# A change to a kernel

A Trainium2 kernel in raw Bass. Each change is traced through the code before it is run; then its result is given, and at the end why.

## The inputs

From the reference program:

~~~python
D_MODEL = 1024
BATCH = 1
SEQ = 256
DEPTH = 1
MIX_WIDTH = D_MODEL
DN_HEADS = 4
DN_HEAD_DIM = MIX_WIDTH // 2 // DN_HEADS
DN_WIDTH = DN_HEADS * DN_HEAD_DIM
CONV_WIDTH = 4
CHUNK = 64
POOL_WINDOWS = (2, 4, 8, 16)
POOL_GROUPS = len(POOL_WINDOWS)
POOL_WIDTH = MIX_WIDTH - DN_WIDTH
POOL_GROUP_DIM = POOL_WIDTH // POOL_GROUPS
IN_WIDTH = 4 * DN_WIDTH + 2 * DN_HEADS + POOL_WIDTH
PEER_HEADS = 8
N_KEYS = 128
N_EXPERTS = N_KEYS * N_KEYS
PEER_QUERY_DIM = 256
PEER_HALF = PEER_QUERY_DIM // 2
PEER_TOPK = 16
PEER_TOKEN_BLOCK = 128
EPS = 1e-6
PLE_DIM = 256
MOBA_HEADS = 8
MOBA_HEAD_DIM = D_MODEL // 16
MOBA_WIDTH = MOBA_HEADS * MOBA_HEAD_DIM
MOBA_BLOCK = 256
MOBA_TOPK = 3
MOBA_Q_CHUNK = 64
RET_HEADS = 4
RET_HEAD_DIM = D_MODEL // 8
RET_WIDTH = RET_HEADS * RET_HEAD_DIM
RET_CHUNK = 256
MIX_WIDTH_2 = MOBA_WIDTH + RET_WIDTH
IN_PROJ_WIDTH = 3 * MOBA_WIDTH + 4 * RET_WIDTH
SEQ_PAD_MULTIPLE = 256
D_FF = 2816
CONV_WIDTH_2 = 3
RMS_EPS = 1e-6
GN_EPS = 1e-5
def setup_inputs(seed=0):
    out = dict(first_inputs(seed))
    for name, value in second_inputs(seed + 1).items():
        if name != "x":
            out[name + "_2"] = value
    return out
def setup_inputs(seed=0):
    import zlib
    import numpy as np
    out = dict(_drawn_inputs(seed))
    spreads = {}
    factors = {'dn_norm_w': 3.133,
     'attn_norm_2': 3.216,
     'ret_norm_2': 7.194,
     'ffn_norm_2': 11.895,
     'conv_b_2': 31.267,
     'ple_norm_2': 200.0,
     'final_norm_2': 23.887,
     'p_2': 8.0,
     'w_ple_2': 8.0,
     'w_ple_gate_2': 8.0}
    for name, (base, spread) in spreads.items():
        noise = np.random.default_rng([zlib.crc32(name.encode()), seed]).standard_normal(out[name].shape)
        drawn = base * np.exp(spread * noise) if base else spread * noise
        out[name] = __import__('jax').numpy.asarray(drawn.astype(out[name].dtype))
    for name, factor in factors.items():
        out[name] = (out[name] * factor).astype(out[name].dtype)
    return out
~~~

## The kernel

This version passes the check below. Parts that the changes do not touch are left out, as marked.

~~~python
import concourse.bass as bass
from concourse import mybir
from contextlib import ExitStack
import numpy as np
F32 = mybir.dt.float32
F32R = mybir.dt.float32r
BF16 = mybir.dt.bfloat16
U32 = mybir.dt.uint32
ALU = mybir.AluOpType
ACT = mybir.ActivationFunctionType
AX = mybir.AxisListType
P = 128
T = 256
TB = T // P
D = 1024
KT = D // P
TW = KT * P
DH = 4
NI = TB * DH
PG = 4
NH = 8
TOPK = 16
NEG = -3.0e38
EPS = 1e-6
MH, MD = 8, 64
# ... lines 26 to 37 stand in the diff
N_PROJ1 = 20
W_OUT1 = W_PROJ1 + N_PROJ1
W_QUERY = W_OUT1 + KT
N_QUERY = 2 * NH
W_EXP = W_QUERY + N_QUERY
N_EXP = P
W_UP = W_EXP + N_EXP
W_V2 = W_UP + N_EXP
W_QK2 = W_V2 + KT
N_QK2 = 8
W_RET2 = W_QK2 + N_QK2
N_RET2 = 12
W_OUT2 = W_RET2 + N_RET2
W_FF = W_OUT2 + KT
W_PLE = W_FF + 3 * FF
W_PLEG = W_PLE + 2
N_TILES = W_PLEG + KT
RING = 4
LEAD = 3
assert N_TILES % 4 == 0
# ... lines 58 to 67 left out
out_done dve_step ones_ready w_hi w_lo w_used raw0 raw1 x_sq ssq norm_ms norm_sqrt norm_h src_hi operand
# ... lines 69 to 71 left out
cv_exp zero_ok zeroed count_in pick scat gd0 gd1 idxT idxT_sb gate_parts oh_eq oh1 g_ps g_mul gelu p_hi p_split s_ps s_max s_exp
s_norm pt_ps pt_sb ao_ps ao_sb v_sb rs_ps rs_sb ro_ps rxc r_sq r_ms r_sqrt mix_ret evac2 rg_done ff_conv
ff_gelu ff_mul ff_hi ff_split ple_gate ple_hi ple_op ple_add""".split()
def program(nc, x_t, vecs, wts, c1, gate_w, rows, w_pool, keys, c2, ple_t, out):
    ctx = ExitStack()
    with ctx:
# ... lines 78 to 80 left out
        def place(name, shape, dt=F32, at=None):
            size = int(np.prod(shape)) * (2 if dt == BF16 else 4)
            size = -(-size // 32) * 32
            if at is None:
                at, top[0] = top[0], top[0] + size
            else:
                at[0], at = at[0] + size, at[0]
            return nc.alloc_sbuf_tensor_at(name, [P] + list(shape), dt, offset=at)
        raw = place("raw", [2, 2 * TW])
# ... lines 90 to 93 left out
        ident = place("ident", [P])
# ... lines 95 to 103 left out
        aux = [small]
        v16 = place("v16", [TB, 2, TOPK], at=aux)
        i16 = place("i16", [TB, 2, TOPK], U32, at=aux)
        i16f = place("i16f", [TB, 2, TOPK], at=aux)
        b = list(aux)
        cand = place("cand", [TB, TOPK * TOPK], at=aux)
        eq = place("eq", [TB, TOPK, TOPK], at=b)
        cv = place("cv", [2, TB, TOPK], at=aux)
        ci = place("ci", [TB, TOPK], U32, at=aux)
        cj = place("cj", [2, TB, TOPK], U32, at=aux)
        cf = place("cf", [2, TB, TOPK], at=aux)
        key = place("key", [2, TB, NH, TOPK], at=aux)
        gsum = place("gsum", [3, TB], at=aux)
        count = place("count", [P + TB], at=aux)
        assert aux[0] <= small + 4 * KT * T
        aux = [small + 4 * KT * T]
        gate = place("gate", [TB, NH, TOPK], at=aux)
# ... lines 121 to 134 stand in the diff
        gd = place("gd", [2, 4, T], at=aux)
        assert aux[0] <= small + 4 * KT * T
        arena = top[0]
        ea = place("ea", [N_EXP, T])
        end = top[0]
        assert end <= nc.sbuf_usable_end, end
        a = [arena]
        h32 = place("h32", [KT, T], at=a)
        sq = place("sq", [KT, T], at=a)
        rstd = place("rstd", [TB], at=a)
        rms = place("rms", [TB], at=a)
        common = a[0]
        cst = place("cst", [11 * P + PG * T], at=a)
        U1 = cst[:, 0:P]
        CL = cst[:, P:2 * P]
# ... lines 150 to 190 left out
        assert a[0] <= end, a[0] - end
        col = {}
        c = 0
        for n, w in (("ba", 16), ("beta", 8), ("nbeta", 8), ("t1", 8), ("t2", 8), ("e", 8), ("l", 8), ("ea", 4),
# ... lines 195 to 200 left out
        kk = place("kk", [2 * NH, P], at=a)
        assert a[0] <= arena + 4 * T * N_EXP // 2
        sc_at = N_EXP - 4 * NH // 2
        a = [arena + 4 * T * sc_at]
        sc = place("sc", [TB, 2 * NH, P], at=a)
        assert a[0] <= end
# ... lines 207 to 232 left out
        assert a[0] <= end
        dense = nc.dram_tensor("gates_dense", (N_EXP * P * T, 1), F32).ap()
        ps = ctx.enter_context(nc.psum_tensor("ps", [P, 8, 512], F32))
        flat = ps[:, :, :].rearrange("p b n -> p (b n)")
        def bank(b0, n, base=0):
            return flat[:, b0 * 512 + base:b0 * 512 + base + n]
        def vcol(name, j=0):
            return vec[:, CV[name] + j:CV[name] + j + 1]
        def b3(ap, n):
            return ap.unsqueeze(2).to_broadcast([P, ap.shape[1], n])
        def m3(ap, n):
            return ap.unsqueeze(1).to_broadcast([P, n, ap.shape[1]])
        block = ctx.enter_context(nc.Block())
        def raw_tile(half, k):
            return raw[:, half, k * TW:(k + 1) * TW]
        @block.sync
        def _(sp):
            sp.dma_start(x[:, :, :], x_t).then_inc(s["x_in"], 16)
            sp.dma_start(vec[:, :], vecs).then_inc(s["vec_in"], 16)
# ... lines 252 to 263 stand in the diff
            sp.wait_ge(s["out_done"], 64)
        @block.gpsimd
        def _(pl):
            pl.dma_start(ident[:, :], c1[:, 11 * P + PG * T:12 * P + PG * T]).then_inc(s["ident_in"], 16)
            pl.dma_start(gw[:, :, :], gate_w).then_inc(s["gate_w_in"], 16)
            pl.dma_start(row[:, :], rows.partition_broadcast(P)).then_inc(s["row_in"], 16)
            pl.dma_start(cst[:, :], c1[:, 0:11 * P + PG * T]).then_inc(s["c1_in"], 16)
            pl.dma_start(wp[:, :, :], w_pool).then_inc(s["wpool_in"], 16)
            blank = pf[:, :, :].rearrange("p a t -> p (a t)")
            nc.gpsimd.memset(blank, 0.0).then_inc(s["zero_ok"], 1)
            pl.wait_ge(s["zero_ok"], 1)
            rows_ = dense.rearrange("(p a b) o -> p a (b o)", p=P, b=2 * T)
            n_rows = rows_.shape[1] // 4
            for part in range(4):
                pl.wait_ge(s["evac"], 4 * part + 2)
                pl.dma_start(rows_[:, part * n_rows:(part + 1) * n_rows, :], m3(blank, n_rows)).then_inc(s["zeroed"], 16)
            pl.wait_ge(s["operand"], 8)
            pl.dma_start(kk[:, :, :], keys).then_inc(s["keys_in"], 16)
            pl.wait_ge(s["seeded"], 1)
# ... lines 283 to 304 stand in the diff
        def split_hi(act, u, j, quad=None):
            if quad is None:
                if u >= N_TILES:
                    return
                act.wait_ge((s["raw0"], s["raw1"])[j // 2], 16 * (u // 4 + 1))
                if u >= RING:
                    act.wait_ge(s["w_used"], u - RING + 1)
            else:
                act.wait_ge((s["raw0"], s["raw1"])[j // 2], quad * 16 + 16)
                act.wait_ge(s["w_used"], quad * 4 + (j - RING + 1))
            nc.scalar.activation(whi[:, j, :], raw_tile(j // 2, j % 2), ACT.Copy).then_inc(s["w_hi"], 1)
        def split_lo(dve, u, j, quad=None):
            if quad is None:
                if u >= N_TILES:
                    return
                dve.wait_ge(s["w_hi"], u + 1)
                if u >= RING:
                    dve.wait_ge(s["w_used"], u - RING + 1)
            else:
                dve.wait_ge(s["w_hi"], quad * 4 + (j + 1))
                dve.wait_ge(s["w_used"], quad * 4 + (j - RING + 1))
            nc.vector.tensor_tensor(wlo[:, j, :], raw_tile(j // 2, j % 2), whi[:, j, :].bitcast(F32),
                                    ALU.subtract).then_inc(s["w_lo"], 1)
        def products(out_ap, wh, wl, xh, xl, first, last):
            nc.tensor.matmul(out_ap, wh, xh, start=first, stop=False, skip_group_check=True)
            nc.tensor.matmul(out_ap, wh, xl, start=False, stop=False, skip_group_check=True)
            return nc.tensor.matmul(out_ap, wl, xh, start=False, stop=last, skip_group_check=True)
        def w_k(j, k):
            return whi[:, j, k * P:(k + 1) * P], wlo[:, j, k * P:(k + 1) * P]
        def gemm_tile(pe, j, dst, content=None):
            for n in range(KT):
                if content is not None and n % 2 == 0:
# ... lines 337 to 352 left out
        USED_BEFORE = [0, W_OUT1, W_QUERY, W_V2, W_OUT2, W_FF, W_PLE]
        def x_quarter(i, q):
            return [(s["x_in"], 16), (s["evac"], W_OUT1 + 2 * q + 2), (s["w_used"], W_V2), (s["norm_h"], 12 + q + 1),
# ... lines 356 to 366 left out
        def norm_act(act, i, first=0):
# ... lines 368 to 370 left out
            for q in range(first, 4):
                squares(act, i, q)
            norm_root(act, i)
            if i == 0:
                split_hi(act, 0, 0)
            if NORM_OP[i] is not None:
# ... lines 377 to 386 left out
        def square_sum(pe, i):
            pe.wait_ge(s["sq_sum"], i + 1)
            for tb in range(TB):
                m = nc.tensor.matmul(bank(NORM_BANK[i], 1, base=tb), sq[:, 0, tb * P:(tb + 1) * P], ones[:, 0:1],
                                     start=True, stop=True)
            m.then_inc(s["ssq"], 1)
        def norm_row(pe, i):
# ... lines 394 to 396 left out
            for tb in range(TB):
                m = along_row(bank(NORM_BANK[i] + 1, P, base=tb * P), rms[:, tb:tb + 1])
# ... lines 399 to 404 left out
        def along_row(dst, col_):
            return nc.tensor.matmul(dst, col_.to_broadcast([P, P]), ident[:, :], start=True, stop=True)
        def norm_dve(dve, ch, i, first=1):
# ... lines 408 to 410 left out
            for q in range(first, 4):
# ... lines 412 to 426 left out
            if i == 0:
                split_lo(dve, 0, 0)
# ... lines 429 to 433 left out
            for q in range(4):
# ... lines 435 to 438 left out
                if NORM_OP[i] is not None and q:
                    operand_dve(dve, NORM_OP[i], h32, q - 1)
            if NORM_OP[i] is not None:
                operand_dve(dve, NORM_OP[i], h32, 3)
        def operand_act(act, n, src, q):
# ... lines 444 to 447 left out
            nc.scalar.activation(pair(ahi, q), pair(src, q), ACT.Copy).then_inc(s["src_hi"], 1)
# ... lines 449 to 457 left out
        def _(pe):
            tm = nc.tensor.matmul
            norm_pe(pe, 0)
            for u in range(N_PROJ1):
                pe.wait_ge(s["w_lo"], u + 1)
# ... lines 463 to 498 left out
                if u == 14:
# ... lines 500 to 505 left out
                    for n in range(TB):
                        for h in range(DH):
                            m = nc.tensor.transpose(i4(2)[:, n * DH + h, :], qkv[:, h, n * P:(n + 1) * P], ident[:, :])
# ... lines 509 to 516 left out
                if u == 17:
                    pe.wait_ge(s["An_ready"], 1)
                    for i in range(NI):
                        m = nc.tensor.transpose(i4(4)[:, i, :], An[:, i, :], ident[:, :])
                    m.then_inc(s["AnT"], 1)
                if u == 18:
                    pe.wait_ge(s["attn_ready"], 1)
                    pe.wait_ge(s["silu_done"], 3)
                    for n in range(TB):
                        for h in range(DH):
                            m = nc.tensor.transpose(i4(6)[:, n * DH + h, :], qkv[:, 2 * DH + h, n * P:(n + 1) * P],
                                                    ident[:, :])
# ... lines 529 to 562 left out
            def pooling(*groups):
                for g in groups:
                    m = tm(bank(0, T, base=g * T), wp[:, g, :], pa[:, g, PAD:], start=True, stop=True)
# ... lines 566 to 575 left out
            for h in range(DH):
                tm(bank(6, P, base=h * T), Wv[:, h, :], attnT[:, h, :], start=True, stop=True)
            pe.wait_ge(s["vn_sb"], 1)
            for h in range(DH):
                o = bank(6, P, base=h * T + P)
# ... lines 581 to 584 left out
            for h in range(DH):
                if h % 2 == 0:
                    pe.wait_ge(s["o_sq"], h // 2 + 1)
                for n in range(TB):
                    m = tm(bank(2, 1, base=h * TB + n), sq[:, h, n * P:(n + 1) * P], ones[:, 0:1],
# ... lines 590 to 592 left out
            for i in range(NI):
                m = along_row(bank(4, P, base=i * P), col["o_r"][:, i:i + 1])
                if i % 4 == 3:
                    m.then_inc(s["o_bc"], 1)
            for n in range(KT):
                pe.wait_ge(s["w_lo"], W_OUT1 + n + 1)
# ... lines 599 to 601 left out
            def seed(*banks):
                for b0 in banks:
                    m = tm(bank(4 + b0, 512), ident[:, :], x[:, 2 * b0:2 * b0 + 2, :],
# ... lines 605 to 612 left out
            def scores(slot, key):
                for tb in range(TB):
                    m = tm(bank(2 + slot % 2, P, base=tb * P), qs[:, slot, tb * P:(tb + 1) * P], key,
                           start=True, stop=True)
                m.then_inc(s["sc_ps"], 1)
            for j in range(4):
                pe.wait_ge(s["w_lo"], W_QUERY + j + 1)
# ... lines 620 to 626 left out
            with pe.Fori(1, N_QUERY // 4) as i:
                for j in range(4):
                    pe.wait_ge(s["w_lo"], i * 4 + (W_QUERY + j + 1))
# ... lines 630 to 633 left out
                    scores((j - 1) % 4, kk[:, bass.ds(i * 4 + (j - 1), 1), :].rearrange("p a n -> p (a n)"))
            pe.wait_ge(s["evac"], W_EXP)
            pe.wait_ge(s["scores"], N_QUERY - 2)
            scores(3, kk[:, N_QUERY - 1, :])
            def hidden(j, r):
                gemm_tile(pe, j, bank(r, T))
            for n in range(4):
                pe.wait_ge(s["w_lo"], W_EXP + n + 1)
                if n >= 2:
                    pe.wait_ge(s["gelu"], n - 1)
                hidden(n, n % 2)
            with pe.Fori(1, CHOSEN_AT // 4) as i:
                for n in range(4):
                    pe.wait_ge(s["w_lo"], i * 4 + (W_EXP + n + 1))
                    pe.wait_ge(s["gelu"], i * 4 + (n - 1))
                    hidden(n, n % 2)
            for n in range(CHOSEN_AT, GROUPS_AT):
                pe.wait_ge(s["w_lo"], W_EXP + n + 1)
                pe.wait_ge(s["gelu"], n - 1)
                hidden(n % 4, n % 2)
# ... lines 654 to 662 stand in the diff
                    for part in range(3):
                        m = tm(bank(2 + j, SPLIT, base=t * SPLIT), oh2[:, j, :, t], oh1[:, j, part, :, t],
                               start=part == 0, stop=part == 2)
# ... lines 666 to 685 stand in the diff
                m.then_inc(s["w_used"], 1)
            with pe.Fori(0, N_EXP // 4) as i:
                for n in range(4):
                    pe.wait_ge(s["w_lo"], i * 4 + (W_UP + n + 1))
                    pe.wait_ge(s["p_split"], i * 4 + (n + 1))
                    add_outer(n, phi[:, n % 2, :], plo[:, n % 2, :])
            pe.wait_ge(s["gelu"], N_EXP)
            for k in range(KT):
                u = W_V2 + k
                pe.wait_ge(s["w_lo"], u + 1)
                if k % 2 == 0:
                    pe.wait_ge(s["operand"], 4 * 3 + k // 2 + 1)
                j = u % 4
                for tb in range(TB):
                    for half in range(2):
                        m = products(bank(2 * tb + half, 512), ahi[:, k, tb * P:(tb + 1) * P],
                                     alo[:, k, tb * P:(tb + 1) * P], whi[:, j, half * 512:(half + 1) * 512],
# ... lines 703 to 709 left out
            for n in range(N_QK2):
                pe.wait_ge(s["w_lo"], W_QK2 + n + 1)
# ... lines 712 to 720 left out
            def att_scores(h):
# ... lines 722 to 726 left out
                tm(bank(2 + h % 2, T, base=P), qk2[rows_, jt, P:T], qk2[rows_, 4 + jt, 0:T], start=True, stop=True)\
                    .then_inc(s["s_ps"], 1)
            def att_transposed(h):
# ... lines 730 to 732 left out
                for q in range(3):
                    m = nc.tensor.transpose(bank(4 + h % 2, P, base=q * P), pr[:, h % 2, q * P:(q + 1) * P],
                                            ident[:, :])
                m.then_inc(s["pt_ps"], 1)
            def att_out(h):
# ... lines 738 to 742 left out
                vh = lambda tb: vv[:, tb, h * MD:(h + 1) * MD]
# ... lines 744 to 746 left out
            def ret_scores(r):
# ... lines 748 to 752 left out
                tm(bank(2 + r % 2, P, base=T), qk2[:, 12 + r, P:T], qk2[:, 8 + r, P:T], start=True, stop=True)\
                    .then_inc(s["rs_ps"], 1)
            att_scores(0)
            for n in range(N_RET2):
                if n + 1 < MH:
                    att_scores(n + 1)
                pe.wait_ge(s["w_lo"], W_RET2 + n + 1)
# ... lines 760 to 768 left out
            for r in range(RH):
                pe.wait_ge(s["rs_sb"], r + 1)
                vr = lambda tb: vv[:, tb, 512 + r * P:512 + (r + 1) * P]
                o = lambda tb: bank(0, P, base=(r * TB + tb) * P)
# ... lines 773 to 778 left out
            for k in range(KT):
                pe.wait_ge(s["w_lo"], W_OUT2 + k + 1)
                pe.wait_ge(s["operand"], 4 * 4 + k // 2 + 1)
                add_outer(k % RING, ahi[:, k, :], alo[:, k, :])
                if k == 0:
                    pe.wait_ge(s["r_norm"], 1)
                    for i in range(RH * TB):
                        m = nc.tensor.transpose(bank(2, P, base=i * P), ro[:, i, :], ident[:, :])
# ... lines 787 to 789 left out
            for f in range(FF):
                u = W_FF + (3 * f - 1 if f else 0)
                v = f % 2
                for n in range(2):
                    pe.wait_ge(s["w_lo"], u + n + 1)
# ... lines 795 to 799 left out
                if f:
                    pe.wait_ge(s["w_lo"], u + 3)
                    pe.wait_ge(s["ff_split"], f)
                    add_outer((u + 2) % 4, phi[:, (f - 1) % 2, :], plo[:, (f - 1) % 2, :])
            pe.wait_ge(s["w_lo"], W_PLE)
            pe.wait_ge(s["ff_split"], FF)
            add_outer((W_PLE - 1) % 4, phi[:, (FF - 1) % 2, :], plo[:, (FF - 1) % 2, :])
            def embedding(i):
                pe.wait_ge(s["w_lo"], W_PLE + i + 1)
                for n in range(4):
                    for k in range(2):
                        m = products(bank(4 + 2 * i, T, base=n * T), *w_k((W_PLE + i) % 4, 2 * n + k),
# ... lines 812 to 819 left out
            for n in range(KT):
                u = W_PLEG + n
                pe.wait_ge(s["w_lo"], u + 1)
# ... lines 823 to 827 left out
        def _(act):
            A = nc.scalar.activation
            norm_act(act, 0)
            for u in range(1, LEAD):
                split_hi(act, u, u % 4)
            def hi_for(u):
                split_hi(act, u + LEAD, (u + LEAD) % 4)
            act.wait_ge(s["gate_w_in"], 16)
            A(gw_hi[:, :, :], gw[:, :, :], ACT.Copy).then_inc(s["gw_hi"], 1)
            for u in range(N_PROJ1):
                hi_for(u)
                act.wait_ge(s["w_used"], u + 1)
                if u < 12:
                    A(qkv[:, u, :], bank(u % 2, T), ACT.Copy, scale=vcol("conv", 3 * 12 + u))
                    A(qraw[:, u, 3:], bank(u % 2, T), ACT.Copy).then_inc(s["evac"], 1)
                elif u < 16:
                    A(zs[:, u - 12, :], bank(u % 2, T), ACT.Silu).then_inc(s["evac"], 1)
                else:
                    A(pp[:, u - 16, PAD:], bank(u % 2, T), ACT.Copy).then_inc(s["evac"], 1)
                if u == 3:
# ... lines 848 to 853 left out
                    A(col["ea"], row[:, 4:8], ACT.Exp).then_inc(s["gate_ea"], 1)
# ... lines 855 to 876 left out
                if u == 18:
                    act.wait_ge(s["AnT"], 1)
                    A(AnT[:, :, :], i4(4), ACT.Copy).then_inc(s["AnT_sb"], 1)
            for l in range(1, 7):
                for c in range(TB):
                    act.wait_ge(s["U"], 2 * l - 1 + c)
                    A(of(Us, c), of(i4(2), c), ACT.Copy).then_inc(s["U_sb"], 1)
            act.wait_ge(s["w_ps"], 1)
            A(of(Wv, 0), of(i4(2), 0), ACT.Copy).then_inc(s["w_sb"], 1)
            act.wait_ge(s["kcd_ps"], 1)
            A(kcdT[:, :, :], i4(4)[:, 0:DH, :], ACT.Copy).then_inc(s["kcd_sb"], 1)
            act.wait_ge(s["w_ps"], 2)
            A(of(Wv, 1), of(i4(2), 1), ACT.Copy).then_inc(s["w_sb"], 1)
            act.wait_ge(s["s1_ps"], 1)
            A(S1[:, :, :], i4(5)[:, 0:DH, :], ACT.Copy).then_inc(s["s1_sb"], 1)
# ... lines 892 to 897 left out
            for g in range(PG):
                m = A(h32[:, DH + g, :], bank(0, T, base=g * T), ACT.Copy, scale=vcol("pool_scale", g))
# ... lines 900 to 913 left out
            for j in range(4):
                hi_for(W_QUERY + j)
                act.wait_ge(s["w_used"], W_QUERY + j + 1)
                A(qs[:, j, :], bank(j % 2, T), ACT.Copy).then_inc(s["evac"], 1)
                if j:
                    act.wait_ge(s["sc_ps"], j)
                    A(sc[:, :, j - 1, :], bank(2 + (j - 1) % 2, T).rearrange("p (b n) -> p b n", b=TB), ACT.Copy)\
                        .then_inc(s["scores"], 1)
            with act.Fori(1, N_QUERY // 4) as i:
                for j in range(4):
                    split_hi(act, None, (j + LEAD) % 4, i + (W_QUERY // 4 + (1 if j + LEAD >= 4 else 0)))
                    act.wait_ge(s["w_used"], i * 4 + (W_QUERY + j + 1))
                    act.wait_ge(s["sc_ps"], i * 4 + (j - 3))
                    A(qs[:, j, :], bank(j % 2, T), ACT.Copy).then_inc(s["evac"], 1)
                    act.wait_ge(s["sc_ps"], i * 4 + j)
                    A(sc[:, :, bass.ds(i * 4 + (j - 1), 1), :].rearrange("p b a n -> p b (a n)"),
                      bank(2 + (j - 1) % 2, T).rearrange("p (b n) -> p b n", b=TB), ACT.Copy).then_inc(s["scores"], 1)
            act.wait_ge(s["sc_ps"], N_QUERY)
            A(sc[:, :, N_QUERY - 1, :], bank(3, T).rearrange("p (b n) -> p b n", b=TB), ACT.Copy).then_inc(s["scores"], 1)
            row_of = lambda e: ea[:, e, :] if isinstance(e, int) else \
                ea[:, bass.ds(e, 1), :].rearrange("p a t -> p (a t)")
            def gelu(n, quad=None):
                u = W_EXP + n + LEAD
                if quad is None:
                    split_hi(act, u, u % 4)
                    act.wait_ge(s["w_used"], W_EXP + n + 1)
                    A(row_of(n), bank(n % 2, T), ACT.Gelu).then_inc(s["gelu"], 1)
                else:
# ... lines 942 to 956 stand in the diff
            for h in range(NH):
                act.wait_ge(s["cv_ready"], h + 1)
                A(cv[:, h % 2, :, :], cv[:, h % 2, :, :], ACT.Exp).then_inc(s["cv_exp"], 1)
                until = EXP_AT[h + 1] if h + 1 < NH else CHOSEN_AT
                with act.Fori(EXP_AT[h] // 4, until // 4) as i:
                    for n in range(4):
                        gelu(n, i)
            for n in range(CHOSEN_AT, GROUPS_AT):
# ... lines 965 to 972 stand in the diff
            for n in range(N_EXP - 4, N_EXP - 1):
                gelu(n)
            hi_for(W_UP - 1)
            p_hi(0)
            act.wait_ge(s["w_used"], W_UP)
            A(row_of(N_EXP - 1), bank((N_EXP - 1) % 2, T), ACT.Gelu).then_inc(s["gelu"], 1)
            split_hi(act, W_UP + LEAD, (W_UP + LEAD) % 4)
# ... lines 980 to 990 stand in the diff
                squares(act, 2, q)
            hi_for(W_V2)
            A(warm[:, 2:3], ones[:, 0:1], ACT.Sqrt)
            for u in range(W_V2 + 1, W_V2 + 4):
                hi_for(u)
            norm_root(act, 2)
            hi_for(W_V2 + 4)
            for q in range(4):
                squares(act, 3, q)
            for u in range(W_V2 + 5, W_QK2):
                hi_for(u)
            norm_root(act, 3)
            hi_for(W_QK2)
            hi_for(W_QK2 + 1)
            act.wait_ge(s["w_used"], W_QK2)
            act.wait_ge(s["scale_ok"], 1)
            for b0 in range(4):
                m = A(vv[:, b0 // 2, (b0 % 2) * 512:(b0 % 2 + 1) * 512], bank(b0, 512), ACT.Copy,
# ... lines 1009 to 1012 left out
            def att_pt(h):
# ... lines 1014 to 1016 left out
                A(pT[:, h % 2, :], bank(4 + h % 2, 3 * P), ACT.Copy).then_inc(s["pt_sb"], 1)
# ... lines 1018 to 1053 left out
            for f in range(FF):
# ... lines 1055 to 1066 left out
                A(phi[:, f % 2, :], pf[:, f % 2, :], ACT.Copy).then_inc(s["ff_hi"], 1)
                if f == 2:
                    act.wait_ge(s["ple_in"], 16)
                    A(pthi[:, :, :], pt[:, :, :], ACT.Copy).then_inc(s["ple_hi"], 1)
# ... lines 1071 to 1082 left out
        def _(dve):
# ... lines 1084 to 1089 left out
            for u in range(1, LEAD):
                split_lo(dve, u, u % 4)
            def lo_for(u):
                split_lo(dve, u + LEAD, (u + LEAD) % 4)
# ... lines 1094 to 1096 left out
            V.tensor_tensor(gw_lo[:, :, :], gw[:, :, :], gw_hi[:, :, :].bitcast(F32), ALU.subtract).then_inc(s["gw_lo"], 1)
            for n in range(N_PROJ1):
                lo_for(n)
# ... lines 1100 to 1106 left out
                if n == 1:
                    dve.wait_ge(s["ba_row"], 1)
                    V.tensor_copy(ba[0:8, :], bank(3, T, base=T)[0:8, :]).then_inc(s["ba_sb"], 1)
# ... lines 1110 to 1117 left out
                if n == 4:
# ... lines 1119 to 1121 left out
                    ch(V.scalar_tensor_tensor(bv("g"), bv("l"), -1.0, m3(col["ea"], TB), ALU.mult, ALU.mult))
# ... lines 1123 to 1125 left out
                if n == 7:
                    dve.wait_ge(s["gb"], 1)
                    ch(V.tensor_copy(col["gc"], bank(3, NI, base=16)))
                    ch(V.tensor_tensor(X[:, :, :], i4(6), b3(col["gc"], P), ALU.subtract))
# ... lines 1130 to 1166 left out
                if n == 19:
# ... lines 1168 to 1170 left out
                    V.tensor_tensor(TT[:, :, :], TT[:, :, :], m3(ident[:, :], NI), ALU.add).then_inc(s["tt_ok"], 2)
# ... lines 1172 to 1177 left out
            for l in range(1, 7):
# ... lines 1179 to 1196 left out
                if l == 5:
                    V.tensor_tensor(pa[:, :, PAD:], pa[:, :, PAD:], pp[:, :, PAD:], ALU.subtract).then_inc(s["pooled"], 1)
            dve.wait_ge(s["vn_ps"], 1)
            dve.wait_ge(s["w_sb"], 2)
            V.tensor_tensor(of(Wv, 1), of(Wv, 1), i4(4)[:, 0:DH, :], ALU.subtract).then_inc(s["vn_sb"], 1)
# ... lines 1202 to 1207 left out
            for p in range(2):
                two = lambda b0: bank(b0 + p, 2 * T).rearrange("p (h t) -> p h t", h=2)
                dve.wait_ge(s["o_bc"], p + 1)
                ch(V.tensor_tensor(pair(rn, p), two(4), pair(zs, p), ALU.mult))
                V.scalar_tensor_tensor(pair(h32, p), two(6), vcol("dn_norm"), pair(rn, p), ALU.mult, ALU.mult)\
# ... lines 1213 to 1216 left out
            for n in range(KT):
                u = W_OUT1 + n
                lo_for(u)
# ... lines 1220 to 1226 left out
            def next_tile(n=1):
                for _ in range(n):
                    lo_for(at[0])
# ... lines 1230 to 1235 left out
            next_tile(LEAD)
# ... lines 1237 to 1249 left out
            over_k = lambda ap: ap.unsqueeze(3).to_broadcast([P, TB, TOPK, TOPK])
            over_j = lambda ap: ap.unsqueeze(2).to_broadcast([P, TB, TOPK, TOPK])
            eq3 = eq[:, :, :, :].rearrange("p b k j -> p (b k) j")
            cand4 = cand[:, :, :].rearrange("p b (k j) -> p b k j", k=TOPK)
            def candidates(h):
                dve.wait_ge(s["scores"], 2 * h + 2)
                top16(lambda k: v16[:, k[0], k[1], :], lambda k: i16[:, k[0], k[1], :],
                      lambda k: sc[:, k[0], 2 * h + k[1], :], [(tb, c) for tb in range(TB) for c in range(2)], 0.28)
                ch(V.tensor_tensor(cand4, over_k(v16[:, :, 0, :]), over_j(v16[:, :, 1, :]), ALU.add))
                spend(0.7)
            def choose(h):
                best = cv[:, h % 2, :, :]
                top16(lambda tb: best[:, tb, :], lambda tb: ci[:, tb, :], lambda tb: cand[:, tb, :], [0, 1], 0.42)
                ch(V.tensor_copy(gsum[:, 0, :], best[:, :, 0]))
                V.tensor_tensor(best, best, b3(gsum[:, 0, :], TOPK), ALU.subtract).then_inc(s["cv_ready"], 1)
                assert at[0] - W_EXP <= EXP_AT[h], (h, at[0] - W_EXP)
                spend(0.3)
            def locate(h):
# ... lines 1268 to 1275 left out
                for c in range(2):
                    ch(V.tensor_tensor(eq3, b3(cf[:, c, :, :].rearrange("p b k -> p (b k)"), TOPK),
                                       m3(count[:, 0:TOPK], TB * TOPK), ALU.is_equal))
# ... lines 1279 to 1281 left out
                    ch(V.tensor_reduce(out=key[:, c, :, h, :], in_=eq[:, :, :, :], op=ALU.add, axis=AX.X))
                    spend(0.7)
                where = cf[:, 0, :, :]
                ch(V.scalar_tensor_tensor(where, key[:, 0, :, h, :], float(P), key[:, 1, :, h, :], ALU.mult, ALU.add))
                V.scalar_tensor_tensor(spot[:, :, h, :], where, float(T), b3(count[:, P:], TOPK), ALU.mult, ALU.add)
                spend(0.3)
            def weigh(h):
                assert at[0] - W_EXP > EXP_AT[h], (h, at[0] - W_EXP)
# ... lines 1290 to 1293 left out
                V.tensor_tensor(gate[:, :, h, :], soft, b3(gsum[:, 2, :], TOPK), ALU.mult).then_inc(s["pick"], 1)
                spend(0.5)
            dve.wait_ge(s["seeded"], 1)
            for h in range(NH):
# ... lines 1298 to 1300 left out
                choose(h)
                locate(h)
            next_tile(max(0, W_EXP + EXP_AT[NH - 1] + 1 - at[0]))
            weigh(NH - 1)
            assert at[0] <= W_EXP + CHOSEN_AT, at[0] - W_EXP
            next_tile(W_EXP + CHOSEN_AT + 1 - at[0])
            def one_hots(t, j):
                v1, v2 = (kT[:, q, bass.ds(t, GT)] if not isinstance(t, int) else kT[:, q, t:t + GT] for q in range(2))
                V.tensor_tensor(oh2[:, j, :, :], iota[:, :, :], m3(v2, P), ALU.is_equal)
                V.tensor_tensor(oheq[:, j, :, :], iota[:, 0:SPLIT, :], m3(v1, SPLIT), ALU.is_equal)\
                 .then_inc(s["oh_eq"], 1)
            def first_keys_gated(g, t, j):
                dve.wait_ge(s["oh_eq"], g + 1)
                v = gT[:, :, t:t + GT] if isinstance(t, int) else gT[:, :, bass.ds(t, GT)]
# ... lines 1315 to 1333 stand in the diff
            dve.wait_ge(s["gate_parts"], 1)
            next_tile()
            lay_out(0)
            next_tile()
            lay_out(1)
            next_tile(W_EXP + GROUPS_AT - at[0])
# ... lines 1340 to 1390 stand in the diff
            for q in range(4):
                for k in (2 * q, 2 * q + 1):
                    m = V.tensor_scalar(h32[:, k, :], bank(4, T, base=k * T), wm[:, k:k + 1], None, ALU.mult)
                m.then_inc(s["norm_h"], 1)
                if q:
                    operand_dve(dve, 3, h32, q - 1)
            operand_dve(dve, 3, h32, 3)
            lo_for(W_V2)
            for q in range(1, 4):
                square_add(dve, ch, 2, q)
            for q in range(4):
                V.tensor_copy(pair(x, q), accumulated(q)).then_inc(s["x_got"], 1)
            for u in range(W_V2 + 1, W_V2 + 4):
                lo_for(u)
# ... lines 1405 to 1412 left out
            lo_for(W_V2 + 4)
# ... lines 1414 to 1423 left out
            for u in range(W_V2 + 5, W_QK2):
                lo_for(u)
# ... lines 1426 to 1433 left out
            for n in range(N_QK2):
                lo_for(W_QK2 + n)
# ... lines 1436 to 1461 left out
            for n in range(N_RET2):
                if n + 1 < MH:
                    att_bias(n + 1)
                lo_for(W_RET2 + n)
# ... lines 1466 to 1473 left out
            for p in range(2):
# ... lines 1475 to 1479 left out
                V.tensor_tensor(of4(ro), o, b3(rst[:, 0, 4 * p:4 * p + 4], P), ALU.subtract).then_inc(s["rxc"], 1)
# ... lines 1481 to 1484 left out
            lo_for(W_OUT2)
# ... lines 1486 to 1488 left out
            for r in range(RH):
                dve.wait_ge(s["rt_ps"], r // 2 + 1)
                dve.wait_ge(s["rg_done"], r + 1)
                m = V.scalar_tensor_tensor(mix2[:, RH + r, :], bank(2, T, base=r * T), vcol("ret_norm", r),
# ... lines 1493 to 1495 left out
            lo_for(W_OUT2 + 1)
            for q in range(2, 4):
                operand_dve(dve, 4, mix2, q)
            for u in range(W_OUT2 + 2, W_FF):
                lo_for(u)
            norm_dve(dve, ch, 4)
            for f in range(FF):
                u = W_FF + (3 * f - 1 if f else 0)
                v = f % 2
                lo_for(u)
# ... lines 1506 to 1514 left out
                lo_for(u + 1)
# ... lines 1516 to 1520 left out
                if f:
                    lo_for(u + 2)
                dve.wait_ge(s["ff_hi"], f + 1)
                V.tensor_tensor(plo[:, v, :], pf[:, v, :], phi[:, v, :].bitcast(F32), ALU.subtract)\
                 .then_inc(s["ff_split"], 1)
                if f == 2:
                    dve.wait_ge(s["ple_hi"], 1)
                    V.tensor_tensor(ptlo[:, :, :], pt[:, :, :], pthi[:, :, :].bitcast(F32), ALU.subtract)\
                     .then_inc(s["ple_op"], 1)
            lo_for(W_PLE - 1)
            norm_dve(dve, ch, 5)
            lo_for(W_PLE)
            lo_for(W_PLE + 1)
            for n in range(KT):
                lo_for(W_PLEG + n)
# ... lines 1536 to 1546 left out
def interleaved(first, second, third=None):
    last = third if third is not None else second
# ... lines 1549 to 1624 left out
~~~

## The check

Each version is built for the chip and then run in the instruction-level simulator with its race detector on. The run must end, and the outputs must be finite and agree with the reference within bounds. A version can fail by a data race, a semaphore race, a deadlock, NaN or inf, wrong values, a read of memory that it has not written, or a refusal by the build. The simulator fills memory that was never written with NaN and refuses most reads of bytes that still belong to an earlier tile. The race detector takes semaphore waits and drains, with what follows from them, as order. Queue order serves between TensorE's matmuls and transposes, except in the row-tile case below; on another engine it does not order a compute instruction's write after an earlier compute instruction's read, whatever the distance. It also counts as data races, when nothing orders them, two engines on one PSUM bank and 32-partition quadrant, reads included; two matmuls from different row tiles of one tiling mode into one bank and quadrant; and two Pool instructions in which different Q7 cores both read or both write the same 16 partitions, the cores being counted from each operand's start partition. A wait on an engine's compute instruction covers its earlier compute instructions. Most reads of SBUF or PSUM bytes last written under another tensor's name are refused, padding included.

## Change 1, to the kernel above

~~~diff
--- before.py
+++ after.py
@@ -26,12 +26,11 @@
 RH = 4
 BEAT = 1.66
 EXP_AT = (0, 8, 20, 28, 40, 48, 60, 72)
-SPLIT = 56
+SPLIT = 88
 GT = 4
-N_GROUPS = T // GT
-CHOSEN_AT = 76
-GROUPS_AT = 80
-GROUPS_OF = (2, 1, 1)
+N_GROUPS = P // GT
+CHOSEN_AT = 88
+GROUPS_AT = 92
 FF = 2816 // P
 PAD = 16
 W_PROJ1 = 0
@@ -121,14 +120,14 @@
         spot = place("spot", [TB, NH, TOPK], U32, at=aux)
         assert aux[0] <= aux_end
         aux = [small]
-        kT = place("kT", [2, T], BF16, at=aux)
-        gT = place("gT", [3, T], BF16, at=aux)
-        grest = place("grest", [T], at=aux)
+        kT = place("kT", [2, P], BF16, at=aux)
+        gT = place("gT", [3, P], BF16, at=aux)
+        grest = place("grest", [P], at=aux)
         iota = place("iota", [P, GT], BF16, at=aux)
-        oh2 = place("oh2", [2, P, GT], BF16, at=aux)
+        oh1 = place("oh1", [2, 3, SPLIT, GT], BF16, at=aux)
         assert aux[0] <= small + 4 * KT * T
         aux = [aux_end]
-        oh1 = place("oh1", [2, 3, SPLIT, GT], BF16, at=aux)
+        oh2 = place("oh2", [2, P, GT], BF16, at=aux)
         oheq = place("oheq", [2, SPLIT, GT], BF16, at=aux)
         assert aux[0] <= top[0]
         aux = [small]
@@ -252,12 +251,38 @@
             rs = (s["raw0"], s["raw1"])
             for p in range(2):
                 sp.dma_start(raw[:, p, :], wts[p]).then_inc(rs[p], 16)
-            with sp.Fori(1, N_TILES // 4) as i:
+            def weights(i):
                 for p in range(2):
                     sp.wait_ge(s["w_hi"], i * 4 + (2 * p - 2))
                     sp.wait_ge(s["w_lo"], i * 4 + (2 * p - 2))
-                    sp.dma_start(raw[:, p, :], wts[bass.ds(i * 2 + p, 1), :, :].rearrange("a p n -> p (a n)"))\
-                      .then_inc(rs[p], 16)
+                    two = wts[i * 2 + p] if isinstance(i, int) else \
+                        wts[bass.ds(i * 2 + p, 1), :, :].rearrange("a p n -> p (a n)")
+                    sp.dma_start(raw[:, p, :], two).then_inc(rs[p], 16)
+            by_tile = dense.rearrange("(n p t) o -> p n (t o)", p=P, t=T)
+            def gates_of(j, par, width):
+                quad = by_tile[:, 4 * par:4 * par + 4, 0:width] if isinstance(j, int) else \
+                    by_tile[:, bass.ds(j * 8 + 4 * par, 4), 0:width]
+                sp.dma_start(gd[:, par, :, 0:width], quad).then_inc((s["gd0"], s["gd1"])[par], 16)
+            with sp.Fori(1, W_UP // 4) as i:
+                weights(i)
+            weights(W_UP // 4)
+            weights(W_UP // 4 + 1)
+            sp.wait_ge(s["scat"], 16 * TOPK * NH)
+            sp.wait_ge(s["g_mul"], N_GROUPS)
+            for par in range(2):
+                gates_of(0, par, P)
+            def up_pair(j, width):
+                for par in range(2):
+                    weights(j * 2 + (W_UP // 4 + par))
+                    sp.wait_ge(s["g_mul"], j * 8 + (N_GROUPS + 4 * par - 4))
+                    gates_of(j, par, width)
+            with sp.Fori(1, SPLIT // 8) as j:
+                up_pair(j, P)
+            sp.wait_ge(s["scat"], 16 * TB * TOPK * NH)
+            with sp.Fori(SPLIT // 8, N_EXP // 8) as j:
+                up_pair(j, T)
+            with sp.Fori(W_V2 // 4, N_TILES // 4) as i:
+                weights(i)
             for q in range(4):
                 sp.wait_ge(s["norm_h"], 24 + q + 1)
                 sp.dma_start(out[:, 2 * q:2 * q + 2, :], h32[:, 2 * q:2 * q + 2, :]).then_inc(s["out_done"], 16)
@@ -283,22 +308,15 @@
             pl.wait_ge(s["norm_h"], 8)
             pl.dma_start(count[:, :], c1[:, 12 * P + PG * T:13 * P + PG * T + TB]).then_inc(s["count_in"], 16)
             pl.wait_ge(s["zeroed"], 64)
-            for h in range(NH):
-                pl.wait_ge(s["pick"], h + 1)
-                if h:
-                    pl.wait_ge(s["scat"], 16 * TB * TOPK * h)
-                for tb in range(TB):
+            for tb in range(TB):
+                for h in range(NH):
+                    pl.wait_ge(s["pick"], h + 1)
+                    if tb or h:
+                        pl.wait_ge(s["scat"], 16 * TOPK * (tb * NH + h))
                     for k in range(TOPK):
                         pl.indirect_dma_start(
                             out=dense, out_offset=bass.IndirectOffsetOnAxis(ap=spot[:, tb, h, k:k + 1], axis=0),
                             in_=gate[:, tb, h, k:k + 1], in_offset=None, compute_op=ALU.add).then_inc(s["scat"], 16)
-            pl.wait_ge(s["scat"], 16 * TB * TOPK * NH)
-            by_tile = dense.rearrange("(n p t) o -> p n (t o)", p=P, t=T)
-            for quad in range(SPLIT // 4, N_EXP // 4):
-                n = quad - SPLIT // 4
-                pl.wait_ge(s["g_mul"], N_GROUPS + (4 * (n - 1) if n >= 2 else 0))
-                pl.dma_start(gd[:, n % 2, :, :], by_tile[:, 4 * quad:4 * quad + 4, :])\
-                  .then_inc((s["gd0"], s["gd1"])[n % 2], 16)
             pl.wait_ge(s["p_split"], N_EXP)
             pl.dma_start(cs2[:, :], c2).then_inc(s["c2_in"], 16)
             pl.dma_start(pt[:, :, :], ple_t).then_inc(s["ple_in"], 16)
@@ -654,9 +672,8 @@
                 if n == CHOSEN_AT:
                     pe.wait_ge(s["pick"], NH)
                     for q in range(3):
-                        for tb in range(TB):
-                            picks = (key[:, 0, tb], key[:, 1, tb], gate[:, tb])[q].rearrange("p h k -> p (h k)")
-                            m = nc.tensor.transpose(bank(2, P, base=q * T + tb * P), picks, ident[:, :])
+                        picks = (key[:, 0, 1], key[:, 1, 1], gate[:, 1])[q].rearrange("p h k -> p (h k)")
+                        m = nc.tensor.transpose(bank(2, P, base=q * P), picks, ident[:, :])
                     m.then_inc(s["idxT"], 1)
             def gate_group(j):
                 for t in range(GT):
@@ -666,20 +683,21 @@
                 m.then_inc(s["g_ps"], 1)
             pe.wait_ge(s["gate_parts"], 1)
             def gated_steps(i, first=False):
-                g = 0
-                for n in range(12):
-                    for _ in range(GROUPS_OF[n % 3]):
-                        pe.wait_ge(s["oh1"], i * 16 + (g + 1))
-                        if not first or g >= 2:
-                            pe.wait_ge(s["g_mul"], i * 16 + (g - 1))
-                        gate_group(g % 2)
-                        g += 1
-                    pe.wait_ge(s["w_lo"], i * 12 + (W_EXP + GROUPS_AT + n + 1))
-                    pe.wait_ge(s["gelu"], i * 12 + (GROUPS_AT + n - 1))
-                    hidden(n % 4, n % 2)
+                for n in range(4):
+                    pe.wait_ge(s["oh1"], i * 4 + (n + 1))
+                    if not first or n >= 2:
+                        pe.wait_ge(s["g_mul"], i * 4 + (n - 1))
+                    gate_group(n % 2)
+                    pe.wait_ge(s["w_lo"], i * 4 + (W_EXP + GROUPS_AT + n + 1))
+                    pe.wait_ge(s["gelu"], i * 4 + (GROUPS_AT + n - 1))
+                    hidden(n, n % 2)
             gated_steps(0, True)
-            with pe.Fori(1, (N_EXP - GROUPS_AT) // 12) as i:
+            with pe.Fori(1, N_GROUPS // 4) as i:
                 gated_steps(i)
+            for n in range(GROUPS_AT + N_GROUPS, N_EXP):
+                pe.wait_ge(s["w_lo"], W_EXP + n + 1)
+                pe.wait_ge(s["gelu"], n - 1)
+                hidden(n % 4, n % 2)
             def add_outer(j, xh, xl):
                 for k in range(KT):
                     m = products(bank(4, T, base=k * T), *w_k(j, k), xh, xl, False, False)
@@ -942,15 +960,14 @@
                     split_hi(act, None, u % 4, quad + u // 4)
                     act.wait_ge(s["w_used"], quad * 4 + (W_EXP + n + 1))
                     A(row_of(quad * 4 + n), bank(n % 2, T), ACT.Gelu).then_inc(s["gelu"], 1)
-            def p_hi(n, quad=None, gated=0):
+            def p_hi(n, quad=None):
                 if quad is None:
-                    act.wait_ge(s["g_mul"], N_GROUPS)
+                    act.wait_ge(s["g_mul"], N_GROUPS + n + 1)
                     if n >= 2:
                         act.wait_ge(s["w_used"], W_UP + n - 1)
                     A(phi[:, n % 2, :], row_of(n), ACT.Copy).then_inc(s["p_hi"], 1)
                 else:
-                    if gated:
-                        act.wait_ge(s["g_mul"], quad * 4 + (N_GROUPS - SPLIT + n + 1))
+                    act.wait_ge(s["g_mul"], quad * 4 + (N_GROUPS + n + 1))
                     act.wait_ge(s["w_used"], quad * 4 + (W_UP + n - 1))
                     A(phi[:, n % 2, :], row_of(quad * 4 + n), ACT.Copy).then_inc(s["p_hi"], 1)
             act.wait_ge(s["seeded"], 1)
@@ -965,8 +982,8 @@
                 gelu(n)
                 if n == CHOSEN_AT:
                     act.wait_ge(s["idxT"], 1)
-                    A(kT[:, :, :], bank(2, 2 * T).rearrange("p (q t) -> p q t", q=2), ACT.Copy)
-                    A(gT[:, 0, :], bank(3, T), ACT.Copy).then_inc(s["idxT_sb"], 1)
+                    A(kT[:, :, :], bank(2, 2 * P).rearrange("p (q t) -> p q t", q=2), ACT.Copy)
+                    A(gT[:, 0, :], bank(2, P, base=2 * P), ACT.Copy).then_inc(s["idxT_sb"], 1)
             with act.Fori(GROUPS_AT // 4, N_EXP // 4 - 1) as i:
                 for n in range(4):
                     gelu(n, i)
@@ -980,11 +997,10 @@
             for n in range(1, 4):
                 p_hi(n)
                 split_hi(act, W_UP + n + LEAD, (W_UP + n + LEAD) % 4)
-            for first, last, gated in ((4, SPLIT, 0), (SPLIT, N_EXP, 1)):
-                with act.Fori(first // 4, last // 4) as i:
-                    for n in range(4):
-                        p_hi(n, i, gated)
-                        split_hi(act, None, (W_UP + n + LEAD) % 4, i + (W_UP + n + LEAD) // 4)
+            with act.Fori(1, N_EXP // 4) as i:
+                for n in range(4):
+                    p_hi(n, i)
+                    split_hi(act, None, (W_UP + n + LEAD) % 4, i + (W_UP + n + LEAD) // 4)
             act.wait_ge(s["p_split"], N_EXP)
             for q in range(4):
                 operand_act(act, 3, h32, q)
@@ -1315,19 +1331,19 @@
                 V.tensor_tensor(oh1[:, j, :, :, :], oheq[:, j, :, :].unsqueeze(1).to_broadcast([P, 3, SPLIT, GT]),
                                 v.unsqueeze(2).to_broadcast([P, 3, SPLIT, GT]), ALU.mult).then_inc(s["oh1"], 1)
             def lay_out(n, i=None):
-                g, t = (n, n * GT) if i is None else (i * 16 + n, i * (16 * GT) + n * GT)
+                g, t = (n, n * GT) if i is None else (i * 4 + n, i * (4 * GT) + n * GT)
                 if i is not None or n >= 2:
                     dve.wait_ge(s["g_ps"], g - 1)
                 one_hots(t, n % 2)
                 first_keys_gated(g, t, n % 2)
             def apply_gates(n, i=None):
-                g, t = (n, n * GT) if i is None else (i * 16 + n, i * (16 * GT) + n * GT)
+                g, t = (n, n * GT) if i is None else (i * 4 + n, i * (4 * GT) + n * GT)
                 dve.wait_ge(s["g_ps"], g + 1)
-                v = ea[:, 0:SPLIT, t:t + GT] if isinstance(t, int) else ea[:, 0:SPLIT, bass.ds(t, GT)]
+                v = ea[:, 0:SPLIT, P + t:P + t + GT] if isinstance(t, int) else ea[:, 0:SPLIT, bass.ds(t + P, GT)]
                 V.tensor_tensor(v, v, bank(2 + n % 2, GT * SPLIT).rearrange("p (t e) -> p e t", t=GT), ALU.mult)\
                  .then_inc(s["g_mul"], 1)
             dve.wait_ge(s["idxT_sb"], 1)
-            ch(V.tensor_tensor(grest[:, :], bank(3, T), gT[:, 0, :], ALU.subtract))
+            ch(V.tensor_tensor(grest[:, :], bank(2, P, base=2 * P), gT[:, 0, :], ALU.subtract))
             ch(V.tensor_copy(gT[:, 1, :], grest[:, :]))
             ch(V.tensor_tensor(gT[:, 2, :], grest[:, :], gT[:, 1, :], ALU.subtract))
             V.tensor_copy(iota[:, :, :], b3(count[:, 0:P], GT)).then_inc(s["gate_parts"], 1)
@@ -1340,51 +1356,53 @@
             assert at[0] == W_EXP + GROUPS_AT
             def hidden_steps(i, last=False):
                 base = W_EXP + GROUPS_AT + LEAD
-                g = 0
-                for n in range(12):
-                    split_lo(dve, None, (base + n) % 4, i * 3 + (base + n) // 4)
-                    for _ in range(GROUPS_OF[n % 3]):
-                        if not last or g + 2 < 16:
-                            lay_out(g + 2, i)
-                        apply_gates(g, i)
-                        g += 1
-            rounds = (N_EXP - GROUPS_AT) // 12
-            with dve.Fori(0, rounds - 1) as i:
+                for n in range(4):
+                    split_lo(dve, None, (base + n) % 4, i + (base + n) // 4)
+                    if not last or n < 2:
+                        lay_out(n + 2, i)
+                    apply_gates(n, i)
+            dve.wait_ge(s["gelu"], SPLIT)
+            with dve.Fori(0, N_GROUPS // 4 - 1) as i:
                 hidden_steps(i)
-            hidden_steps(rounds - 1, True)
+            hidden_steps(N_GROUPS // 4 - 1, True)
+            assert W_EXP + GROUPS_AT + N_GROUPS == W_UP - 4
             row_of = lambda e: ea[:, e, :] if isinstance(e, int) else \
                 ea[:, bass.ds(e, 1), :].rearrange("p a t -> p (a t)")
             OCT = SPLIT // 8
-            def apply(n, oct_):
-                dve.wait_ge((s["gd0"], s["gd1"])[n // 4 % 2], (oct_ + (n // 8 - OCT + 1)) * 16)
-                e = oct_ * 8 + n
-                V.tensor_tensor(row_of(e), row_of(e), gd[:, n // 4 % 2, n % 4, :], ALU.mult).then_inc(s["g_mul"], 1)
+            def apply(n, oct_, width):
+                dve.wait_ge((s["gd0"], s["gd1"])[n // 4 % 2], (oct_ + (n // 8 + 1)) * 16)
+                v = row_of(oct_ * 8 + n)[:, 0:width]
+                V.tensor_tensor(v, v, gd[:, n // 4 % 2, n % 4, 0:width], ALU.mult).then_inc(s["g_mul"], 1)
             def p_lo(n, oct_):
                 dve.wait_ge(s["p_hi"], oct_ * 8 + (n + 1))
                 V.tensor_tensor(plo[:, n % 2, :], row_of(oct_ * 8 + n), phi[:, n % 2, :].bitcast(F32), ALU.subtract)\
                  .then_inc(s["p_split"], 1)
-            def output_step(n, oct_, first, last):
-                if n + 2 >= first:
-                    apply(n + 2, oct_)
-                if n + 1 < last:
+            def output_step(n, oct_, first, last=False):
+                if not last or n < 6:
+                    apply(n + 2, oct_, T if n + 2 >= first else P)
+                if not last or n < 7:
                     p_lo(n + 1, oct_)
                 u = W_UP + n + LEAD
                 split_lo(dve, None, u % 4, oct_ * 2 + u // 4)
-            dve.wait_ge(s["g_mul"], N_GROUPS)
+            dve.wait_ge(s["gelu"], 2)
+            lo_for(W_UP - 4)
+            apply(0, 0, P)
+            lo_for(W_UP - 3)
+            apply(1, 0, P)
+            lo_for(W_UP - 2)
+            p_lo(0, 0)
+            lo_for(W_UP - 1)
             dve.wait_ge(s["gelu"], N_EXP)
-            p_lo(0, 0)
             with dve.Fori(0, OCT - 1) as o:
                 for n in range(8):
-                    output_step(n, o, 16, 16)
+                    output_step(n, o, 16)
             for n in range(8):
-                output_step(n, OCT - 1, 8, 16)
+                output_step(n, OCT - 1, 8)
             with dve.Fori(OCT, N_EXP // 8 - 1) as o:
                 for n in range(8):
-                    output_step(n, o, 0, 16)
-            for n in range(6):
-                output_step(n, N_EXP // 8 - 1, 0, 16)
-            for n in range(6, 8):
-                output_step(n, N_EXP // 8 - 1, 16, 8)
+                    output_step(n, o, 0)
+            for n in range(8):
+                output_step(n, N_EXP // 8 - 1, 0, True)
             dve.wait_ge(s["w_used"], W_V2)
             ch(V.tensor_tensor(wm[:, :], vec[:, CV["norm_mid"]:CV["norm_mid"] + KT],
                                vec[:, CV["attn_norm"]:CV["attn_norm"] + KT], ALU.mult))
~~~

### Trace

**Step 1. The diff in order.**
- Constants: SPLIT 56 to 88, N_GROUPS 64 to 32, CHOSEN_AT 76 to 88, GROUPS_AT 80 to 92; GROUPS_OF is gone.
- Places: kT, gT and grest shrink to P columns; oh1 moves into `small`; oh2 moves to `aux_end`.
- SP: the weight loop is cut into parts. Gate loads `gates_of` into gd (semaphores gd0, gd1) move here from Pool, interleaved with weights.
- Pool: scatters run tb-outer; the gd loads and the full scat wait go.
- PE: only tb=1 is transposed into bank 2 (idxT). One group per hidden tile, 4 per trip, then a tail of plain hidden tiles.
- ACT: p_hi waits g_mul N_GROUPS+n+1 everywhere; kT and gT are copied from bank 2.
- DVE: apply_gates works on columns P.. of ea; apply takes a width; a new prologue stands before the output loop.

**Step 2. Space and overlays.** `small`: kT 512, gT 768, grest 512, iota 1024, oh1 2·3·88·4·2 = 4224, total 7040 of 8192 bytes. `aux_end`: oh2 2048 + oheq 1408 = 3456, against 3584 before. In `small`, oh1 spans 2816 to 7040, over key (3712 to 5760) and count (5792 to 6336). The last reader of key is the PE transposes, which idxT and idxT_sb order before DVE. The iota copy reads count and increments gate_parts, and `dve.wait_ge(s["gate_parts"], 1)` precedes the first lay_out. The overlay holds. gd fills `small` exactly, and its first load waits for g_mul 32, which follows every reader of oh1 and kT.

**Step 3. PSUM shapes.** Each group writes 4·88 = 352 fp32 columns into bank 2 or 3, below 512. The transposes use 3·128 = 384 columns of bank 2. ACT reads them after idxT, DVE reads gate after idxT_sb, and PE overwrites after gate_parts. No two engines meet there.

**Step 4. Do the early dense reads race with the tb=1 scatters?** The index is `where*T + count[:, P:]`, and the first gd loads take only columns 0:128. The existing kernel already leaves 32 scatters per head into `dense` unordered, so the whole tensor cannot be counted as each one's footprint. On the semaphore side, Pool holds the tb=1 scatters until scat reaches 2048, so SP's wait for 16·16·8 = 2048 is met only by the tb=0 ones. Full-width loads wait for 4096. That closes it, given that count holds token numbers; the input is not printed.

**Step 5. Gating loop.** DVE's base is 44+92+3 = 139. Trip 0 splits tiles 139 to 142, a middle trip i=4 155 to 158, the last i=7 167 to 170. Before group g, DVE has laid out g+1. PE's group g waits oh1 g+1 and, from g=2, g_mul g-1; then its hidden tile 136+g waits w_lo 137+g, already met. `dve.wait_ge(s["gelu"], SPLIT)` covers the ea rows 0 to 87. These 32 groups proceed, ending with w_lo = 171.

**Step 6. SP's weight sequence.** W_EXP=44, W_UP=172, W_V2=300, N_TILES=412. The Fori covers quads 1 to 42, then quads 43 and 44. up_pair j=1 gives 45 and 46, j=10 gives 63 and 64, j=15 gives 73 and 74; the last loop starts at 75. Every quad is loaded once. The waits are, for quad i, half p, w_hi and w_lo at 4i+2p-2:
- quad 43: 170, then 172
- quad 44: 174, then 176

Only after both halves of quad 44 does SP reach the scat and g_mul waits and `gates_of(0, par, P)`.

**Step 7. Can DVE bring w_lo to 174 before it needs gd?** After the gating loop w_lo is 171. The prologue runs in this order:
- `lo_for(W_UP - 4)`: splits tile 171, so w_lo = 172.
- `apply(0, 0, P)`: waits for gd0 at (0+0+1)·16 = 16.
- `lo_for(W_UP - 3)`: splits tile 172, w_lo = 173.
- `apply(1, 0, P)`, then `lo_for(W_UP - 2)` for tile 173, w_lo = 174.

SP passes quad 43 p=1 at w_lo 172, then stands at quad 44 p=0 with `sp.wait_ge(s["w_lo"], i * 4 + (2 * p - 2))` = 174. DVE stands at gd0 ≥ 16. The only printed increment of gd0 is in `gates_of`, behind SP's wait. The only printed increment of w_lo is split_lo on DVE, behind DVE's wait. Neither can move.

**Step 8. Is the count off by one somewhere?** Tile u's split is number u+1, as PE's `pe.wait_ge(s["w_lo"], W_EXP + n + 1)` requires, and `lo_for(u)` splits u+3. The assertion `at[0] == W_EXP + GROUPS_AT` fixes the next call as lo_for(136), tile 139, which is base. The deficit is two splits, so no single off-by-one would remove it.

**Step 9. ACT, for the same load.** gelu(124..126) split tiles 171, 172, 173, and `hi_for(W_UP - 1)` splits 174, so w_hi can reach 175. Then `p_hi(0)` waits for g_mul 33, which comes from apply(0). Tile 175 is split only after that. SP's quad 44 p=1 needs w_hi 176. So a second cycle, SP to ACT to DVE to SP, lies behind the first: even with DVE's splits available, SP would stop there.

**Step 10. Could the others release it?** PE's tail runs hidden tiles 168 to 171, needing w_lo up to 172 and gelu up to 126. It finishes them, then waits for w_lo 173 at the output loop. Pool's scatters finish and it waits for p_split. Neither increments w_lo or gd0.

**Step 11. Remaining places.** gd reuse: up_pair(j) waits g_mul 8j+32+4par-4. For j=1, par=0 that is 36, the four rows of the old half applied. For par=1 it is 40. Its weights come before each load, too, but the run does not get that far. The last output_step skips apply for n=6 and 7, covering rows to 127. Pool no longer waits for all scatters before c2, but p_split 128 follows gd loads that followed scat 4096.

**Step 12. Weighing.** No race or illegal operand was found in the printed lines before the stall. The wait in step 7 closes on every schedule: SP needs w_lo 174 before issuing the first gate load, while DVE needs that load with w_lo at 172. The ACT cycle in step 9 would stop it independently. The run is expected to stop with SP, DVE, ACT, PE and Pool all waiting, so the forecast is a deadlock.

Verdict before the run: it deadlocks (chance of passing: 3 in 100).

### Result

The version deadlocked.

~~~text
DeadlockException: Deadlock detected!
simulate(): machine quiescent with 8 timeline(s) still parked — deadlock:
  Core 0: SP waits for DVE, DVE waits for SP.
  The program has branches, so an instruction said to be still to come may never run.
  Core 0: SP is stuck at I-190 (DMACopy, kernel.py:260): s_w_lo (Sem132) is 172 and must be >= 174. DVE I-10152 (TensorTensor, kernel.py:344) would add 1, but comes 2 instructions after I-10149, where DVE is stuck; 143 more instructions would add to it.
  Core 0: DVE is stuck at I-10149 (TensorTensor, kernel.py:1375): s_gd0 (Sem199) is 0 and must be >= 16. SP I-196 (DMACopy, kernel.py:265) would add 16, but comes 4 instructions after I-190, where SP is stuck; 2 more instructions would add to it.
  Core 0: PE is stuck at I-3431 (RegisterAlu, just before kernel.py:347): s_w_lo (Sem132) is 172 and must be >= 173. DVE I-10152 (TensorTensor, kernel.py:344) would add 1, but comes 2 instructions after I-10149, where DVE is stuck; 143 more instructions would add to it.
  Core 0: ACT is stuck at I-7813 (Activation, kernel.py:968): s_g_mul (Sem207) is 32 and must be >= 33. DVE I-10149 (TensorTensor, kernel.py:1375) would add 1, but DVE is stuck at it; 31 more instructions would add to it.
  Core 0: PL is stuck at I-1214 (DMACopy, kernel.py:321): s_p_split (Sem210) is 0 and must be >= 128. DVE I-10159 (TensorTensor, kernel.py:1378) would add 1, but comes 6 instructions after I-10149, where DVE is stuck; 31 more instructions would add to it.
~~~

## Trying a fix

Steps 6, 7 and 9 found this. SP's `s_w_lo` 172 against 174 is quad 44's first wait; DVE's `s_gd0` 0 against 16 is `apply(0, 0, P)`; ACT's `s_g_mul` 32 against 33 is `p_hi(0)`. The first gate loads must precede `weights(W_UP // 4 + 1)`, which alone breaks both cycles.

~~~diff
--- before.py
+++ after.py
@@ -267,9 +267,9 @@
                 weights(i)
             weights(W_UP // 4)
-            weights(W_UP // 4 + 1)
             sp.wait_ge(s["scat"], 16 * TOPK * NH)
             sp.wait_ge(s["g_mul"], N_GROUPS)
             for par in range(2):
                 gates_of(0, par, P)
+            weights(W_UP // 4 + 1)
             def up_pair(j, width):
                 for par in range(2):
~~~

Quad 43 needs only 172, already reached, so both gd halves load. DVE then splits to 174, `p_hi(0)` passes and tile 175 follows, meeting quad 44's 174 and 176. Row 8 needs quad 45's 180, reached one step earlier; row 12 needs 184, likewise reached. The same spacing holds for later octets. What remains is a race or wrong value beyond the old stall, chiefly between early dense reads and the tb=1 scatters; step 4's argument makes that unlikely. Chance of passing: 84 in 100.

The patched version passed the check.

The run confirms the cure in the checker; the patched version was not run on a chip. No wait is dropped or added, and quad 44 already had to follow splits behind `apply(0, 0, P)`. "quad 44's first wait" is false: `w_hi` ≥ 174 precedes it. "must precede" is too strong: both engines could split first. "reached one step earlier" is false: 180 and 184 come two steps before rows 8 and 12.

## Why change 1 failed

Each queue passes its waits in order, so a load may not stand behind a refill whose required count is reached only after that load, whether the load's consumer raises the count or an engine that waits for the consumer does. The rule comes from the code and the message. Before the change Pool issued the gate loads on its own queue, so they did not stand behind SP's weight refills. A chip would hang as well (not run); the Trainium skill's "Debugging Trainium Hangs" lists unsatisfiable semaphore waits as a cause.

The trace in hindsight. Step 7 decided it, and step 8 rightly recounts a deficit of two splits. Step 9's second cycle is real in the code: `w_hi` stops at 175 against 176. The message names only SP and DVE as the cycle. The patched version has neither, since the gate loads come before quad 44. Step 10's waits of PE and Pool match the message. Step 4 rested on the unprinted contents of `count`; the patched version keeps the early half-width loads and passes, which settles that doubt for the checker only.

To carry over. When loads move onto a queue that also refills a ring buffer, compute every count that the refills ahead of the load wait for. Compare each with the count that its engine can reach without the moved load, both on the load's consumer and on engines that wait for that consumer.
